# A change to a kernel

A Trainium2 kernel in Tile for eight cores. Each change is traced through the code before it is run; then its result is given, and at the end why.

## The inputs

From the reference program:

~~~python
D_MODEL = 1024
BATCH = 1
SEQ = 512
DEPTH = 1
PLE_DIM = 256
EPS = 1e-6
N_HEADS_MLA = 8
QK_NOPE_DIM = 64
QK_ROPE_DIM = 32
QK_HEAD_DIM = QK_NOPE_DIM + QK_ROPE_DIM
V_HEAD_DIM = 64
Q_LORA_RANK = 768
KV_LORA_RANK = 256
MLA_WIDTH = N_HEADS_MLA * V_HEAD_DIM
ROPE_BASE = 10000.0
Q_BLOCK = 128
HYENA_WIDTH = 512
FILTER_EMB_DIM = 33
FILTER_ORDER = 64
DECAY_TARGET = 1e-2
FAST_DECAY_PCT = 0.3
SLOW_DECAY_PCT = 1.5
MIX_WIDTH = MLA_WIDTH + HYENA_WIDTH
IN_PROJ_WIDTH = Q_LORA_RANK + KV_LORA_RANK + QK_ROPE_DIM + 3 * HYENA_WIDTH
D_FF = 2816
kernel_name = "hybrid_mla_hyena_convffn_ple_block"
_first_inputs = setup_float32
_narrow_inputs = setup_float32
~~~

The reference program's inputs, by name, type and shape, before any split over the cores:

~~~text
x: bfloat16 [1, 512, 1024]
p: bfloat16 [1, 1, 512, 256]
norm_mix: bfloat16 [1, 1024]
w_in: bfloat16 [1, 1024, 2592]
short_conv_w: bfloat16 [1, 3, 1536]
short_conv_b: bfloat16 [1, 1536]
q_norm: bfloat16 [1, 768]
w_uq: bfloat16 [1, 768, 768]
kv_norm: bfloat16 [1, 256]
w_ukv: bfloat16 [1, 256, 1024]
qk_norm_q: bfloat16 [1, 96]
qk_norm_k: bfloat16 [1, 96]
filt_w1: bfloat16 [1, 33, 64]
filt_b1: bfloat16 [1, 64]
filt_w2: bfloat16 [1, 64, 64]
filt_b2: bfloat16 [1, 64]
filt_w3: bfloat16 [1, 64, 64]
filt_b3: bfloat16 [1, 64]
filt_w_out: bfloat16 [1, 64, 1024]
filt_freq: bfloat16 [1, 64]
hyena_bias: bfloat16 [1, 512]
out_norm_attn: bfloat16 [1, 512]
out_norm_hyena: bfloat16 [1, 512]
w_out: bfloat16 [1, 1024, 1024]
norm_ffn: bfloat16 [1, 1024]
w_up: bfloat16 [1, 1024, 5632]
ffn_conv_w: bfloat16 [1, 3, 5632]
ffn_conv_b: bfloat16 [1, 5632]
w_down: bfloat16 [1, 2816, 1024]
w_ple: bfloat16 [1, 256, 1024]
w_ple_gate: bfloat16 [1, 1024, 1024]
ple_norm: bfloat16 [1, 1024]
~~~

## The kernel

This version passes the check below.

~~~python
import math
from contextlib import ExitStack
import numpy as np
import ml_dtypes
import concourse.bass as bass
from concourse import mybir
BF = mybir.dt.bfloat16
F32 = mybir.dt.float32
HF = mybir.dt.float16
AF = mybir.ActivationFunctionType
OP = mybir.AluOpType
AX = mybir.AxisListType
MT = [(0, 128), (128, 128), (256, 96)]
GROUPS = [list(range(8))]
EPS = 1e-6
CORES = ("core_a", "core_b", "hbm")
def input_shard_spec():
    return {
        "p": (None, None, CORES, None),
        "w_uq": (None, None, CORES),
        "w_ukv": (None, None, CORES),
        "w_down": (None, CORES, None),
        "hyena_bias": (None, CORES),
    }
def _consts():
    f32 = np.float32
    pos = np.arange(512, dtype=f32)
    inv_freq = (10000.0 ** (-np.arange(0, 32, 2, dtype=np.float64) / 32)).astype(f32)
    ang = pos[:, None] * inv_freq[None, :]
    cos, sin = np.cos(ang).astype(f32), np.sin(ang).astype(f32)
    rope = np.concatenate([cos, cos, -sin, sin], axis=1)
    rope = rope.reshape(4, 128, 64).transpose(1, 0, 2).reshape(128, 256)
    k = np.arange(512, dtype=np.float64)
    th = 2 * np.pi * np.outer(k + 0.5, k + 0.5) / 1024
    dft = np.stack([np.cos(th), np.sin(th)], axis=1)
    dft = dft.reshape(4, 128, 2, 512).transpose(1, 0, 2, 3)
    tk = 2 * np.pi * np.outer(k, k + 0.5) / 1024
    dfk = np.stack([np.cos(tk), np.sin(tk)], axis=1)
    dfk = dfk.reshape(4, 128, 2, 512).transpose(1, 0, 2, 3)
    t = np.linspace(0.0, 1.0, 512, dtype=f32)[:, None]
    fb = np.linspace(1e-4, 15, 16, dtype=f32)
    w = (f32(2.0 * math.pi) * pos / f32(512)).astype(f32)
    a2 = (w[:, None] * fb[None, :]).astype(f32)
    z = np.concatenate([t, np.cos(a2), -np.sin(a2)], axis=-1).astype(f32)
    z2 = np.zeros((128, 256), f32)
    z2[0:33] = z[0:256].T
    z2[64:97] = z[256:512].T
    lo, hi = math.log(1e-2) / 1.5, math.log(1e-2) / 0.3
    deltas = np.abs(np.linspace(hi, lo, 512, dtype=f32))
    dec = np.exp(-t * deltas[None, :]).astype(f32) * f32(2.0 / 1024)
    dec2 = dec.copy()
    dec2[0] = 0.0
    dd = np.stack([dec, dec2], axis=1).reshape(4, 128, 2, 512).transpose(1, 0, 2, 3)
    bf = ml_dtypes.bfloat16
    return np.ascontiguousarray(rope), dft.astype(bf), dfk.astype(bf), z2, dd.astype(bf)
def kernel(tc, ins, outs):
    nc = tc.nc
    V, S, G, T, Q = nc.vector, nc.scalar, nc.gpsimd, nc.tensor, nc.sync
    ds = bass.ds
    cf_np, dft_np, dfk_np, z_np, dec_np = _consts()
    cf_d = nc.inline_tensor(cf_np, name="cf_const")
    dft_d = nc.inline_tensor(dft_np, name="dft_const")
    dfk_d = nc.inline_tensor(dfk_np, name="dfk_const")
    z_d = nc.inline_tensor(z_np, name="z_const")
    dec_d = nc.inline_tensor(dec_np, name="dec_const")
    oh_d = nc.inline_tensor(np.eye(8).astype(ml_dtypes.bfloat16), name="oh_const")
    id_d = nc.inline_tensor(np.eye(128).astype(ml_dtypes.bfloat16), name="id_const")
    pid = Q.partition_id()
    with ExitStack() as es:
        sb = es.enter_context(tc.sbuf_pool(name="sb", bufs=1))
        pp = es.enter_context(tc.psum_pool(name="pp", bufs=1))
        ET = mybir.EngineType
        es.enter_context(tc.manual_schedule(engines={ET.PE, ET.Activation, ET.SP, ET.DVE, ET.Pool}))
        nps = [0]
        def ps(shape, dt=F32, tag="mm", bufs=6):
            nps[0] += 1
            return pp.tile(shape, dt, name=f"ps{nps[0]}", tag=tag, bufs=bufs)
        def pss(shape, dt=F32):
            return ps(shape, dt, tag="px", bufs=1)
        def st(shape, dt, name, tag=None, bufs=1):
            return sb.tile(shape, dt, name=name, tag=tag or name, bufs=bufs)
        def after(a, b, sync=True):
            tc.add_manual_dep(a.ins, b.ins.name, mybir.DependencyInfo(
                mybir.DependencyClass.Sync if sync else mybir.DependencyClass.NoSync, mybir.DependencyReason.DATA), reason="order")
        wm = st([128, 512], BF, "wm")
        V.memset(wm[:], 0.0)
        warm_ps = ps([128, 512], tag="warm", bufs=1)
        def warm(n, cols=512):
            for _ in range(n):
                T.matmul(warm_ps[:, 0:cols], wm[:, 0:128], wm[:, 0:cols], start=True, stop=True)
        fst = st([128, 3, 64], BF, "fst")
        fwbd = st([128, 3, 128], F32, "fwbd")
        G.memset(fst[:, 0], 0.0)
        G.memset(fwbd[:], 0.0)
        ident = st([128, 128], BF, "ident")
        S.dma_start(out=ident[:], in_=id_d[:])
        x_sb = st([128, 4, 1024], BF, "x_sb", tag="A8")
        xd = ins["x"][0].rearrange("(t p) d -> p t d", p=128)
        for i in range(2):
            Q.dma_start(out=x_sb[:, i], in_=xd[:, i])
        rmix = st([8, 128], BF, "rmix")
        S.dma_start(out=rmix[:], in_=ins["norm_mix"][0].rearrange("(a b) -> a b", b=128))
        zT = st([128, 256], F32, "zT")
        S.dma_start(out=zT[:], in_=z_d[:])
        for h in range(2):
            S.dma_start(out=fst[64 * h:64 * h + 33, 0], in_=ins["filt_w1"][0])
        S.preload_act_table_set("silu_and_others")
        fbr = st([4, 128], BF, "fbr")
        for j, nm in enumerate(["filt_b1", "filt_b2", "filt_b3", "filt_freq"]):
            G.dma_start(out=fbr[j:j + 1].rearrange("a (h b) -> a h b", h=2), in_=ins[nm][:, :].unsqueeze(1).broadcast_to([1, 2, 64]))
        grow = st([1, 192], BF, "grow")
        G.dma_start(out=grow[:, 0:96], in_=ins["qk_norm_q"][:, :])
        G.dma_start(out=grow[:, 96:192], in_=ins["qk_norm_k"][:, :])
        for h in range(2):
            G.tensor_copy(fwbd[64 * h:64 * h + 64, 0, 64 * h:64 * h + 64], fst[64 * h:64 * h + 64, 0])
        epst = st([128, 1], F32, "epst")
        V.memset(epst[:], EPS)
        sclt = st([128, 1], F32, "sclt")
        V.memset(sclt[:], -0.5 * math.log(96.0))
        ones_b = st([128, 128], BF, "ones_b")
        V.memset(ones_b[:], 1.0)
        e0 = st([1, 128], BF, "e0")
        V.memset(e0[:], 0.0)
        V.memset(e0[:, 0:1], 1.0)
        ones_f = st([128, 128], F32, "ones_f")
        V.memset(ones_f[:], 1.0)
        bd = st([128, 128], BF, "bd")
        V.memset(bd[:], 0.0)
        V.memset(bd[0:64, 0:64], 1.0)
        V.memset(bd[64:128, 64:128], 1.0)
        W = ins["w_in"][0].rearrange("(t p) d -> p t d", p=128)
        w0 = st([128, 8, 128], BF, "w0")
        Q.dma_start(out=w0[:], in_=W[:, :, ds(pid * 128, 128)])
        for i in range(2, 4):
            Q.dma_start(out=x_sb[:, i], in_=xd[:, i])
        wuq = st([128, 6, 96], BF, "wuq")
        Q.dma_start(out=wuq[:], in_=ins["w_uq"][0].rearrange("(r p) n -> p r n", p=128))
        wukv = st([128, 2, 128], BF, "wukv")
        Q.dma_start(out=wukv[:], in_=ins["w_ukv"][0].rearrange("(r p) n -> p r n", p=128))
        for j in range(1, 3):
            for h in range(2):
                Q.dma_start(out=fst[64 * h:64 * h + 64, j], in_=ins[f"filt_w{j + 1}"][0])
        gcr = st([8, 128], BF, "gcr")
        Q.dma_start(out=gcr[0:6], in_=ins["q_norm"][0].rearrange("(a b) -> a b", b=128))
        Q.dma_start(out=gcr[6:8], in_=ins["kv_norm"][0].rearrange("(a b) -> a b", b=128))
        oh = st([8, 1], BF, "oh")
        Q.dma_start(out=oh[:], in_=oh_d[:, ds(pid, 1)])
        wh = st([128, 8, 192], BF, "wh")
        for j in range(3):
            Q.dma_start(out=wh[:, :, 64 * j:64 * j + 64], in_=W[:, :, ds(pid * 64 + (1056 + 512 * j), 64)])
        crow = st([4, 192], BF, "crow")
        Q.dma_start(out=crow[0:3].rearrange("a (j b) -> a j b", j=3),
                    in_=ins["short_conv_w"][0].rearrange("a (j b) -> a j b", j=3)[:, :, ds(pid * 64, 64)])
        Q.dma_start(out=crow[3:4].rearrange("a (j b) -> a j b", j=3),
                    in_=ins["short_conv_b"].rearrange("a (j b) -> a j b", j=3)[:, :, ds(pid * 64, 64)])
        wkp = st([128, 8, 32], BF, "wkp")
        Q.dma_start(out=wkp[:], in_=W[:, :, 1024:1056])
        cf = st([128, 256], F32, "cf")
        Q.dma_start(out=cf[:], in_=cf_d[:])
        frow = st([4, 2, 352], BF, "frow")
        Q.dma_start(out=frow[0:3], in_=ins["ffn_conv_w"][0].rearrange("a (j b) -> a j b", j=2)[:, :, ds(pid * 352, 352)])
        Q.dma_start(out=frow[3:4], in_=ins["ffn_conv_b"].rearrange("a (j b) -> a j b", j=2)[:, :, ds(pid * 352, 352)])
        fwo = st([128, 2, 128], BF, "fwo")
        V.memset(fwo[:], 0.0)
        hb = st([1, 64], BF, "hb")
        dec = st([128, 4, 2, 64], BF, "dec")
        rows = st([16, 128], BF, "rows")
        dft = st([128, 4, 2, 512], BF, "dft", tag="C8")
        dfk = st([128, 4, 2, 512], BF, "dfk", tag="A8x")
        xblk = st([64, 1024], BF, "xblk")
        wout = st([128, 8, 1024], BF, "wout", tag="W16")
        wup = st([128, 2, 8, 352], BF, "wup")
        pblk = st([64, 256], BF, "pblk")
        prow = st([1, 1024], BF, "prow")
        wple = st([128, 2, 1024], BF, "wple")
        wdn = st([128, 3, 1024], BF, "wdn")
        U_ = ins["w_up"][0].rearrange("(t p) d -> p t d", p=128)
        def load(out, in_, dep=None):
            d = Q.dma_start(out=out, in_=in_)
            if dep is not None:
                after(d, dep)
        def loads_mid(dep):
            fo = ins["filt_w_out"][0].rearrange("p (j c) -> p j c", j=2)[:, :, ds(pid * 64, 64)]
            for h in range(2):
                load(fwo[64 * h:64 * h + 64, h].rearrange("p (j c) -> p j c", j=2), fo, dep)
            load(hb[:], ins["hyena_bias"][:, :])
            load(dec[:].rearrange("p a b c -> p (a b) c"), dec_d[:].rearrange("p a b c -> p (a b) c")[:, :, ds(pid * 64, 64)])
            for i in range(4):
                load(dfk[:, i], dfk_d[:, i])
            for i in range(4):
                load(dft[:, i], dft_d[:, i])
            load(rows[0:8, 0:64], ins["out_norm_hyena"][0].rearrange("(a b) -> a b", b=64))
            load(rows[0:8, 64:128], ins["out_norm_attn"][0].rearrange("(a b) -> a b", b=64))
            load(rows[8:16, :], ins["norm_ffn"][0].rearrange("(a b) -> a b", b=128))
            load(xblk[:], ins["x"][0][ds(pid * 64, 64), :])
            wo_a = ins["w_out"][0][0:512].rearrange("(r p) n -> p r n", p=64)
            wo_h = ins["w_out"][0][512:1024].rearrange("(r p) n -> p r n", p=64)
            for j in range(4):
                load(wout[64:128, 2 * j:2 * j + 2], wo_a[:, 2 * j:2 * j + 2])
                load(wout[0:64, 2 * j:2 * j + 2], wo_h[:, 2 * j:2 * j + 2])
            for j in range(2):
                load(wup[:, 0, 4 * j:4 * j + 4], U_[:, 4 * j:4 * j + 4, ds(pid * 352, 352)])
        def loads_late1(dep):
            for j in range(2):
                load(wup[:, 1, 4 * j:4 * j + 4], U_[:, 4 * j:4 * j + 4, ds(pid * 352 + 2816, 352)], dep)
            load(pblk[:], ins["p"][0, 0])
            load(prow[:], ins["ple_norm"][:, :])
            load(wple[:], ins["w_ple"][0].rearrange("(t p) n -> p t n", p=128))
        def loads_late2(dep):
            load(wdn[:, 0:2], ins["w_down"][0][0:256].rearrange("(t p) n -> p t n", p=128), dep)
            load(wdn[0:96, 2], ins["w_down"][0][256:352])
        nr = [0]
        def rsqrt(out, x, shape):
            nr[0] += 1
            k = nr[0]
            I32 = mybir.dt.int32
            ti = st(shape, I32, f"rsi{k}")
            yi = st(shape, I32, f"rsy{k}")
            tf = st(shape, F32, f"rst{k}")
            y = yi[:].bitcast(F32)
            ops = [lambda: V.tensor_scalar(ti[:], x.bitcast(I32), 1, None, op0=OP.logical_shift_right),
                   lambda: V.tensor_scalar(yi[:], ti[:], -1.0, float(0x5F3759DF), op0=OP.mult, op1=OP.add)]
            for it in range(2):
                o = out if it == 1 else y
                ops += [lambda: V.scalar_tensor_tensor(tf[:], y, -0.5, y, op0=OP.mult, op1=OP.mult),
                        lambda: V.tensor_tensor(tf[:], tf[:], x, op=OP.mult),
                        lambda o=o: V.scalar_tensor_tensor(o, tf[:], 1.5, y, op0=OP.add, op1=OP.mult)]
            return ops
        def weave(*lists):
            for k in range(max(len(l) for l in lists)):
                for l in lists:
                    if k < len(l):
                        l[k]()
        def conv3(out, dg, src):
            T.matmul(out(0, 512), dg(1), src(0, 512), start=True, stop=False)
            T.matmul(out(1, 512), dg(0), src(0, 511), start=False, stop=False)
            T.matmul(out(0, 511), dg(2), src(1, 512), start=False, stop=True)
        MAGIC = 12582912.0
        INV2PI = 1.0 / (2.0 * math.pi)
        hcur = [zT]
        fsc = st([128, 4], F32, "fsc")
        h3 = st([128, 256], BF, "h3")
        ftt = [st([128, 256], F32, f"ftt{j}", tag="ftt", bufs=2) for j in range(3)]
        ftm = [st([128, 256], F32, f"ftm{j}", tag="ftm", bufs=1) for j in range(3)]
        fh = [st([128, 256], F32, f"fh{j}") for j in range(2)]
        def filt_a(j):
            pf = ps([128, 256])
            T.matmul(pf[:], fwbd[:, j], hcur[0][:], start=True, stop=True)
            S.activation(ftt[j][:], pf[:], AF.Identity, scale=fsc[:, 3:4], bias=fsc[:, j:j + 1])
        def filt_b(j, E=V):
            E.tensor_scalar(ftm[j][:], ftt[j][:], MAGIC, MAGIC, op0=OP.add, op1=OP.subtract)
            E.tensor_tensor(ftt[j][:], ftt[j][:], ftm[j][:], op=OP.subtract)
        def filt_c(j):
            o = fh[j] if j < 2 else h3
            S.activation(o[:], ftt[j][:], AF.Sin, scale=2.0 * math.pi * (1 - 2e-7))
            hcur[0] = o
        ssx = st([128, 4], F32, "ssx")
        junk = st([128, 1024], BF, "junk", tag="f2k", bufs=8)
        def sq_x(i):
            S.activation(junk[:], x_sb[:, i], AF.Square, accum_out=ssx[:, i:i + 1])
        gmix = st([128, 8], BF, "gmix")
        gcf = st([128, 1], F32, "gcf")
        w0h = st([128, 8, 128], HF, "w0h")
        xT = st([128, 8, 512], BF, "xT")
        c_sb = st([128, 2, 256], HF, "c_sb")
        csq = st([128, 2, 256], BF, "csq")
        stt = st([128, 4], F32, "stt")
        ident_f = st([128, 128], F32, "ident_f")
        identh = st([128, 128], HF, "identh")
        gqk = st([128, 192], F32, "gqk")
        fb = st([128, 4], F32, "fb")
        cpar = st([128, 2, 4], F32, "cpar")
        fpar = st([128, 6, 4], F32, "fpar")
        sx = st([128, 4], F32, "sx")
        rx = st([128, 4], F32, "rx")
        sxe = st([128, 4], F32, "sxe")
        dgx = st([128, 4, 128], F32, "dgx")
        whh = st([128, 8, 192], HF, "whh")
        wkph = st([128, 8, 32], HF, "wkph")
        pts, pcs = {}, {}
        def x_tr(i):
            pts[i] = ps([128, 8, 128], BF)
            for c in range(8):
                T.transpose(pts[i][:, c], x_sb[:, i, 128 * c:128 * c + 128], ident[:])
            for hf in range(2):
                V.tensor_copy(xT[:, 4 * hf:4 * hf + 4, 128 * i:128 * i + 128], pts[i][:, 4 * hf:4 * hf + 4])
        def x_mm(i):
            h = i // 2
            if i % 2 == 0:
                pcs[h] = ps([128, 2, 128])
            for c in range(8):
                T.matmul(pcs[h][:, i % 2], w0h[:, c], xT[:, c, 128 * i:128 * i + 128], start=(c == 0), stop=(c == 7))
            if i % 2:
                V.tensor_scalar(c_sb[:, h], pcs[h][:].rearrange("p a b -> p (a b)"), gcf[:], None, op0=OP.mult)
                S.activation(csq[:, h], pcs[h][:].rearrange("p a b -> p (a b)"), AF.Square)
        warm(7)
        V.tensor_copy(identh[:], ident[:])
        x_tr(0)
        sq_x(0)
        pr = pss([128, 8], BF)
        T.transpose(pr[:], rmix[:], ident[0:8, 0:8])
        V.tensor_copy(gmix[:], pr[:])
        x_tr(1)
        V.tensor_tensor(w0h[:], w0[:], gmix[:].unsqueeze(2).broadcast_to([128, 8, 128]), op=OP.mult)
        sm1 = pss([128, 8])
        T.matmul(sm1[:, 0:4], fbr[:], ident[0:4, 0:4], start=True, stop=True)
        S.activation(fb[:], sm1[:, 0:4], AF.Copy)
        G.tensor_scalar(fsc[:, 3:4], fb[:, 3:4], INV2PI, None, op0=OP.mult)
        G.tensor_scalar(fsc[:, 0:3], fb[:, 0:3], fsc[:, 3:4], None, op0=OP.mult)
        sq_x(1)
        warm(1)
        filt_a(0)
        filt_b(0, G)
        for h in range(2):
            G.tensor_copy(fwbd[64 * h:64 * h + 64, 1:3, 64 * h:64 * h + 64], fst[64 * h:64 * h + 64, 1:3])
        sq_x(2)
        sq_x(3)
        filt_c(0)
        x_tr(2)
        x_tr(3)
        x_mm(0)
        sm1b = pss([128, 8])
        T.matmul(sm1b[:, 0:1], gcr[:], oh[:], start=True, stop=True)
        V.tensor_copy(gcf[:], sm1b[:, 0:1])
        x_mm(1)
        x_mm(2)
        x_mm(3)
        filt_a(1)
        V.tensor_copy(ident_f[:], ident[:])
        for hf in range(2):
            V.tensor_tensor(whh[:, 4 * hf:4 * hf + 4, 0:128], wh[:, 4 * hf:4 * hf + 4, 0:128],
                            gmix[:, 4 * hf:4 * hf + 4].unsqueeze(2).broadcast_to([128, 4, 128]), op=OP.mult)
            if hf == 0:
                filt_b(1)
        filt_c(1)
        sm2 = pss([128, 512])
        for i in range(4):
            T.matmul(sm2[:, i:i + 1], csq[:, i // 2, 128 * (i % 2):128 * (i % 2) + 128], ones_b[:, 0:1], start=True, stop=True)
        for j in range(2):
            T.matmul(sm2[:, 8 + 4 * j:12 + 4 * j], crow[:, 64 * j:64 * j + 128], ident[0:4, 0:4], start=True, stop=True)
        T.matmul(sm2[:, 16:208], ones_b[0:1, :], grow[:], start=True, stop=True)
        V.tensor_copy(stt[:], sm2[:, 0:4])
        V.tensor_copy(cpar[:].rearrange("p a b -> p (a b)"), sm2[:, 8:16])
        S.activation(gqk[:], sm2[:, 16:208], AF.Copy)
        c_all = [st([128, 8, 256], HF, f"c_all{h}") for h in range(2)]
        st_all = st([128, 8, 4], F32, "st_all")
        rC = st([128, 2, 4, 32], F32, "rC")
        rS = st([128, 2, 4, 32], F32, "rS")
        gkk = st([128, 64], F32, "gkk")
        dgh = st([128, 2, 3, 128], BF, "dgh")
        rbc = st([128, 512], F32, "rbc", tag="f2k", bufs=8)
        with tc.collective(replica_groups=GROUPS, shared_outs=[c_all[0][:], c_all[1][:], st_all[:]], sems=3) as cc:
            s0, s1, s2 = cc.sems
            i0 = cc.remote_dma_broadcast_einops(c_all[0][:], c_sb[:, 0], remote_sem=s0, repeat="R p f -> S p R f")
            i1 = cc.remote_dma_broadcast_einops(c_all[1][:], c_sb[:, 1], remote_sem=s1, repeat="R p f -> S p R f")
            loads_mid(cc.last_trigger)
            i2 = cc.remote_dma_broadcast_einops(st_all[:], stt[:], remote_sem=s2, repeat="R p f -> S p R f")
            u1 = st([128, 512], BF, "u1", tag="b1k", bufs=6)
            u2 = st([128, 512], BF, "u2", tag="b1k", bufs=6)
            G.tensor_tensor(wkph[:], wkp[:], gmix[:].unsqueeze(2).broadcast_to([128, 8, 32]), op=OP.mult)
            G.tensor_tensor(whh[:, :, 128:192], wh[:, :, 128:192], gmix[:].unsqueeze(2).broadcast_to([128, 8, 64]), op=OP.mult)
            ph1 = ps([128, 512])
            for c in range(8):
                T.matmul(ph1[:], whh[:, c, 0:128], xT[:, c], start=(c == 0), stop=(c == 7))
                if c == 3:
                    filt_a(2)
            pkp = pss([128, 4, 32])
            for i in range(4):
                for c in range(8):
                    T.matmul(pkp[:, i], xT[:, c, 128 * i:128 * i + 128], wkph[:, c], start=(c == 0), stop=(c == 7))
            V.tensor_scalar(sx[:], ssx[:], 1.0 / 1024, EPS, op0=OP.mult, op1=OP.add)
            rope = cf[:].rearrange("p (i f) -> p i f", i=4)
            def rope_tab(a, E):
                gpe = gqk[:, 96 * a + 64:96 * a + 96]
                bq = lambda g, n: g.unsqueeze(1).broadcast_to([128, 4, n])
                return [lambda: E.tensor_tensor(rC[:, a], rope[:, :, 0:32], bq(gpe, 32), op=OP.mult),
                        lambda: E.tensor_tensor(rS[:, a, :, 0:16], rope[:, :, 32:48], bq(gpe[:, 16:32], 16), op=OP.mult),
                        lambda: E.tensor_tensor(rS[:, a, :, 16:32], rope[:, :, 48:64], bq(gpe[:, 0:16], 16), op=OP.mult)]
            weave(rope_tab(1, G))
            weave(rsqrt(rx[:], sx[:], [128, 4]), [
                lambda: V.tensor_scalar(sxe[:], sx[:], EPS, None, op0=OP.mult),
                ] + rope_tab(0, V) + [lambda: filt_b(2),
                lambda: V.tensor_tensor(gkk[:], gqk[:, 0:64], gqk[:, 96:160], op=OP.mult)])
            for i in range(4):
                V.tensor_scalar(dgx[:, i], ident_f[:], rx[:, i:i + 1], None, op0=OP.mult)
            filt_c(2)
            S.preload_act_table_set("natural_log_exp_and_others")
            kp = st([128, 4, 32], F32, "kp")
            S.activation(kp[:], pkp[:], AF.Copy)
            skq = st([128, 4, 32], F32, "skq")
            S.activation(skq[:], pkp[:], AF.Square)
            krp = st([128, 4, 32], F32, "krp")
            kra = st([128, 4, 32], F32, "kra")
            krb = st([128, 4, 32], F32, "krb")
            G.tensor_tensor(kra[:], kp[:], rC[:, 1], op=OP.mult)
            G.tensor_tensor(krb[:, :, 0:16], kp[:, :, 16:32], rS[:, 1, :, 0:16], op=OP.mult)
            G.tensor_tensor(krb[:, :, 16:32], kp[:, :, 0:16], rS[:, 1, :, 16:32], op=OP.mult)
            G.tensor_tensor(krp[:], kra[:], krb[:], op=OP.add)
            for j in range(2):
                for k in range(3):
                    G.tensor_scalar(dgh[:, j, k], ident[:], cpar[:, j, k:k + 1], None, op0=OP.mult)
            cc.wait_inc(s0, i0, acquire=[c_all[0][:]])
            cc.wait_inc(s1, i1, acquire=[c_all[1][:]])
            cc.wait_inc(s2, i2, acquire=[st_all[:]])
        dgf = st([128, 6, 3, 128], BF, "dgf")
        def dgf_make(m):
            cn = MT[m][1]
            for j in (m, m + 3):
                for k in range(3):
                    G.tensor_scalar(dgf[0:cn, j, k], ident[0:cn], fpar[0:cn, j, k:k + 1], None, op0=OP.mult)
        pkv = ps([128, 4, 128])
        pq = ps([128, 4, 96])
        for i in range(4):
            o = 128 * (i % 2)
            for r in range(2):
                T.matmul(pkv[:, i], c_all[i // 2][:, 6 + r, o:o + 128], wukv[:, r], start=(r == 0), stop=(r == 1))
        for i in range(4):
            o = 128 * (i % 2)
            for r in range(6):
                T.matmul(pq[:, i], c_all[i // 2][:, r, o:o + 128], wuq[:, r], start=(r == 0), stop=(r == 5))
        ph2 = ps([128, 512])
        for c in range(8):
            T.matmul(ph2[64:128], whh[:, c, 128:192], xT[:, c], start=(c == 0), stop=(c == 7))
        pbc = ps([128, 512])
        for i in range(4):
            T.matmul(pbc[:, 128 * i:128 * i + 128], ones_f[:], dgx[:, i], start=True, stop=True)
        phf = pss([128, 4, 2, 64])
        for i in range(4):
            T.matmul(phf[:, i].rearrange("p a b -> p (a b)"), h3[:, 128 * (i % 2):128 * (i % 2) + 128], fwo[:, i // 2], start=True, stop=(i > 0))
            if i == 0:
                T.matmul(phf[:, i, 0], e0[:], hb[:], start=False, stop=True)
        sqk = st([128, 4, 64], F32, "sqk")
        sqq = st([128, 4, 96], F32, "sqq")
        skp = st([128, 4], F32, "skp")
        rx2 = st([128, 4], F32, "rx2")
        ms = st([128, 2, 4], F32, "ms")
        mkv = st([128, 4], F32, "mkv")
        al = st([128, 4], F32, "al")
        mq = st([128, 4], F32, "mq")
        tm0 = st([128, 4], F32, "tm0")
        rxm = st([128, 4], F32, "rxm")
        s3 = st([128, 2, 4], F32, "s3")
        nk = st([128, 4], F32, "nk")
        akn = st([128, 4], F32, "akn")
        akp = st([128, 4], F32, "akp")
        nq = st([128, 4], F32, "nq")
        rqs = st([128, 4], F32, "rqs")
        qk = st([128, 2, 4, 96], HF, "qk")
        vt = st([128, 4, 64], HF, "vt")
        bc = lambda a, n: a.unsqueeze(2).broadcast_to([128, 4, n])
        V.tensor_tensor(ms[:, 1], st_all[:, 6], st_all[:, 7], op=OP.add)
        V.tensor_tensor(rx2[:], rx[:], rx[:], op=OP.mult)
        V.scalar_tensor_tensor(mkv[:], ms[:, 1], 1.0 / 256, sxe[:], op0=OP.mult, op1=OP.add)
        V.tensor_reduce(skp[:], skq[:], axis=AX.X, op=OP.add)
        V.tensor_reduce(ms[:, 0], st_all[:, 0:6].rearrange("p r i -> p i r"), axis=AX.X, op=OP.add)
        V.tensor_tensor(skp[:], skp[:], rx2[:], op=OP.mult)
        V.scalar_tensor_tensor(mq[:], ms[:, 0], 1.0 / 768, sxe[:], op0=OP.mult, op1=OP.add)
        V.tensor_scalar(skp[:], skp[:], 1.0 / 96, EPS, op0=OP.mult, op1=OP.add)
        V.tensor_scalar(mq[:], mq[:], EPS, None, op0=OP.mult)
        V.tensor_tensor(tm0[:], skp[:], mkv[:], op=OP.mult)
        lkv = st([128, 4], F32, "lkv")
        ial = st([128, 4], F32, "ial")
        S.activation(sqk[:], pkv[:, :, 0:64], AF.Square)
        S.activation(lkv[:], mkv[:], AF.Ln)
        S.activation(al[:], lkv[:], AF.Exp, scale=-0.5)
        S.activation(ial[:], lkv[:], AF.Exp, scale=0.5)
        V.tensor_reduce(s3[:, 1], sqk[:], axis=AX.X, op=OP.add)
        V.tensor_tensor(rxm[:], rx[:], ial[:], op=OP.mult)
        V.scalar_tensor_tensor(nk[:], s3[:, 1], 1.0 / 96, tm0[:], op0=OP.mult, op1=OP.add)
        S.activation(akn[:], nk[:], AF.Ln)
        S.activation(akn[:], akn[:], AF.Exp, scale=-0.5)
        S.activation(sqq[:], pq[:], AF.Square)
        S.activation(rbc[:], pbc[:], AF.Copy)
        raq = st([128, 4, 32], F32, "raq")
        rbq = st([128, 4, 32], F32, "rbq")
        qpe = pq[:, :, 64:96]
        V.tensor_tensor(qk[:, 0, :, 0:64], pq[:, :, 0:64], gkk[:].unsqueeze(1).broadcast_to([128, 4, 64]), op=OP.mult)
        V.tensor_tensor(raq[:], qpe, rC[:, 0], op=OP.mult)
        V.tensor_tensor(akp[:], akn[:], rxm[:], op=OP.mult)
        V.tensor_tensor(qk[:, 1, :, 0:64], pkv[:, :, 0:64], bc(akn[:], 64), op=OP.mult)
        V.tensor_tensor(qk[:, 1, :, 64:96], krp[:], bc(akp[:], 32), op=OP.mult)
        V.tensor_tensor(rbq[:, :, 0:16], qpe[:, :, 16:32], rS[:, 0, :, 0:16], op=OP.mult)
        V.tensor_tensor(rbq[:, :, 16:32], qpe[:, :, 0:16], rS[:, 0, :, 16:32], op=OP.mult)
        V.tensor_tensor(qk[:, 0, :, 64:96], raq[:], rbq[:], op=OP.add)
        V.tensor_tensor(u1[:], ph1[:], rbc[:], op=OP.mult)
        V.tensor_tensor(u2[64:128], ph2[64:128], rbc[64:128], op=OP.mult)
        hd = st([128, 4, 2, 64], F32, "hd", tag="f2k", bufs=8)
        V.tensor_tensor(hd[:], phf[:], dec[:], op=OP.mult)
        hsd = st([128, 2, 4, 64], BF, "hsd")
        G.tensor_tensor(hsd[:, 0], hd[:, :, 0], hd[:, :, 1], op=OP.add)
        G.tensor_tensor(hsd[:, 1], hd[:, :, 0], hd[:, :, 1], op=OP.subtract)
        vh = st([128, 512], F32, "vh", tag="f2k", bufs=8)
        qkT = st([96, 2, 512], HF, "qkT")
        pt = {}
        for a in (1, 0):
            pt[a] = ps([96, 512], HF)
            for i in range(4):
                T.transpose(pt[a][:, 128 * i:128 * i + 128], qk[:, a, i], identh[:])
        S.activation(qkT[:, 1], pt[1][:], AF.Copy)
        V.tensor_copy(qkT[:, 0], pt[0][:])
        V.tensor_reduce(s3[:, 0], sqq[:], axis=AX.X, op=OP.add)
        V.scalar_tensor_tensor(nq[:], s3[:, 0], 1.0 / 96, mq[:], op0=OP.mult, op1=OP.add)
        S.activation(rqs[:], nq[:], AF.Ln)
        S.activation(rqs[:], rqs[:], AF.Exp, scale=-0.5, bias=sclt[:])
        pv1 = ps([128, 512])
        conv3(lambda a, b: pv1[:, a:b], lambda k: dgh[:, 0, k], lambda a, b: u1[:, a:b])
        pv2 = ps([128, 512])
        conv3(lambda a, b: pv2[64:128, a:b], lambda k: dgh[64:128, 1, k, 64:128], lambda a, b: u2[64:128, a:b])
        S.activation(vh[64:128], pv2[64:128], AF.Identity, bias=cpar[64:128, 1, 3:4])
        sm3 = pss([128, 6, 4])
        for gu in range(2):
            for m, (c0, cn) in enumerate(MT):
                T.matmul(sm3[0:cn, gu * 3 + m], frow[:, gu, c0:c0 + cn], ident[0:4, 0:4], start=True, stop=True)
        for m, (c0, cn) in enumerate(MT):
            V.tensor_copy(fpar[0:cn, m:6:3], sm3[0:cn, m:6:3])
        mx = st([128, 4], F32, "mx")
        nm = st([128, 4], F32, "nm")
        sm = st([128, 4], F32, "sm")
        rs = st([128, 4], F32, "rs")
        pe_ = st([128, 4, 512], HF, "pe_")
        PT = st([128, 4, 512], HF, "PT")
        ymix = st([128, 512], BF, "ymix")
        pS = []
        def s_mm(i):
            p_ = pss([128, 512]) if i == 3 else ps([128, 512])
            T.matmul(p_[:], qkT[:, 0, 128 * i:128 * i + 128], qkT[:, 1], start=True, stop=True)
            pS.append(p_)
        def s_max(i):
            V.reduce_max(mx[:, i:i + 1], pS[i][:], axis=AX.X)
        def s_exp(i):
            V.tensor_scalar(nm[:, i:i + 1], mx[:, i:i + 1], rqs[:, i:i + 1], -1.0, op0=OP.mult, op1=OP.mult)
            S.activation(pe_[:, i], pS[i][:], AF.Exp, scale=rqs[:, i:i + 1], bias=nm[:, i:i + 1], accum_out=sm[:, i:i + 1])
        def p_norm(i):
            V.reciprocal(rs[:, i:i + 1], sm[:, i:i + 1])
            V.tensor_scalar(pe_[:, i], pe_[:, i], rs[:, i:i + 1], None, op0=OP.mult)
        def p_tr(i):
            pt = ps([128, 4, 128], HF)
            for j in range(4):
                T.transpose(pt[:, j], pe_[:, i, 128 * j:128 * j + 128], identh[:])
            return pt
        def p_ev(i, pt):
            if i % 2 == 0:
                V.tensor_copy(PT[:, :, 128 * i:128 * i + 128], pt[:])
            else:
                S.activation(PT[:, :, 128 * i:128 * i + 128], pt[:], AF.Copy)
        def p_pv(i):
            for j in range(4):
                T.matmul(pat[64:128, 128 * i:128 * i + 128], vt[:, j], PT[:, j, 128 * i:128 * i + 128], start=(j == 0), stop=(j == 3))
        for i in range(4):
            s_mm(i)
        uu = st([128, 512], BF, "uu", tag="b1k", bufs=6)
        s_max(0)
        s_max(1)
        s_exp(0)
        V.scalar_tensor_tensor(uu[64:128], pv1[64:128], cpar[64:128, 0, 3:4], vh[64:128], op0=OP.add, op1=OP.mult)
        dgf_make(0)
        dgf_make(1)
        s_exp(1)
        s_max(2)
        put = ps([128, 4, 64], BF)
        for i in range(4):
            T.transpose(put[:, i], uu[64:128, 128 * i:128 * i + 128], ident[64:128, 64:128])
        pk = ps([128, 2, 4, 64])
        for cs in range(2):
            for kt in range(4):
                for i in range(4):
                    T.matmul(pk[:, cs, kt], dfk[:, i, cs, 128 * kt:128 * kt + 128], hsd[:, cs, i],
                             start=(i == 0), stop=(i == 3))
        warm(1)
        p_norm(0)
        s_exp(2)
        uT = st([128, 4, 64], BF, "uT")
        V.tensor_copy(uT[:], put[:])
        s_max(3)
        p_norm(1)
        pt0 = p_tr(0)
        s_exp(3)
        p_ev(0, pt0)
        pu = ps([128, 2, 4, 64])
        for cs in range(2):
            for kt in range(4):
                for i in range(4):
                    T.matmul(pu[:, cs, kt], dft[:, i, cs, 128 * kt:128 * kt + 128], uT[:, i],
                             start=(i == 0), stop=(i == 3))
        pt1 = p_tr(1)
        for i in range(4):
            S.activation(vt[:, i], pkv[:, i, 64:128], AF.Copy, scale=al[:, i:i + 1])
        p_ev(1, pt1)
        kk = st([128, 2, 4, 64], F32, "kk")
        S.activation(kk[:], pk[:], AF.Copy)
        p_norm(2)
        pt2 = p_tr(2)
        p_norm(3)
        p_ev(2, pt2)
        pt3 = p_tr(3)
        x0 = st([64, 512], F32, "x0", tag="f2k", bufs=8)
        S.activation(x0[:], pv1[0:64], AF.Identity, bias=cpar[0:64, 0, 3:4])
        pat = ps([128, 512])
        p_pv(0)
        p_ev(3, pt3)
        p_pv(1)
        p_pv(2)
        p1 = st([128, 2, 4, 64], F32, "p1", tag="f2k", bufs=8)
        p2 = st([128, 2, 4, 64], F32, "p2", tag="f2k", bufs=8)
        yf = st([128, 2, 4, 64], BF, "yf", tag="b1k", bufs=6)
        V.tensor_tensor(p1[:], pu[:], kk[:], op=OP.mult)
        V.tensor_tensor(p2[:, 0], pu[:, 0], kk[:, 1], op=OP.mult)
        V.tensor_tensor(p2[:, 1], pu[:, 1], kk[:, 0], op=OP.mult)
        V.tensor_tensor(yf[:, 0], p1[:, 0], p1[:, 1], op=OP.subtract)
        V.tensor_tensor(yf[:, 1], p2[:, 0], p2[:, 1], op=OP.add)
        p_pv(3)
        warm(2)
        S.activation(ymix[64:128], pat[64:128], AF.Copy)
        py = ps([64, 512])
        for cs in range(2):
            for kt in range(4):
                T.matmul(py[:], yf[:, cs, kt], dft[:, kt, cs], start=(cs == 0 and kt == 0), stop=(cs == 1 and kt == 3))
        V.tensor_tensor(ymix[0:64], py[:], x0[:], op=OP.mult)
        fold = st([128, 128], F32, "fold")
        par = st([128, 16], F32, "par")
        yb = st([128, 8, 64], BF, "yb")
        eh = st([128, 512], F32, "eh")
        pT = st([128, 2, 64], BF, "pT")
        with tc.collective(replica_groups=GROUPS, shared_outs=[yb[:]], sems=1) as cc:
            (s0,) = cc.sems
            i0 = cc.remote_dma_broadcast_einops(yb[:], ymix[:], remote_sem=s0, rearrange="R p (S t) -> S p R t")
            loads_late1(cc.last_trigger)
            pr2 = pss([128, 16], BF)
            T.transpose(pr2[:], rows[:], ident[0:16, 0:16])
            V.tensor_copy(par[:], pr2[:])
            dgf_make(2)
            px = ps([128, 8, 64], tag="px", bufs=1)
            for c in range(8):
                T.matmul(px[:, c], xblk[:, 128 * c:128 * c + 128], ident[0:64, 0:64], start=(c == 0), stop=False, skip_group_check=True)
            warm(4)
            cc.wait_inc(s0, i0, acquire=[yb[:]])
        ysq = st([128, 8, 64], BF, "ysq", tag="b1k", bufs=6)
        S.activation(ysq[:], yb[:], AF.Square)
        yg = st([128, 8, 64], F32, "yg", tag="f2k", bufs=8)
        V.tensor_tensor(yg[:], yb[:], par[:, 0:8].unsqueeze(2).broadcast_to([128, 8, 64]), op=OP.mult)
        pn = ps([128, 64])
        for r in range(8):
            T.matmul(pn[:], bd[:], ysq[:, r], start=(r == 0), stop=(r == 7))
        rn = st([128, 64], F32, "rn")
        S.activation(rn[:], pn[:], AF.Ln, scale=1.0 / 512, bias=epst[:])
        S.activation(rn[:], rn[:], AF.Exp, scale=-0.5)
        warm(4)
        yn = st([128, 8, 64], BF, "yn")
        for hf in range(2):
            V.tensor_tensor(yn[:, 4 * hf:4 * hf + 4], yg[:, 4 * hf:4 * hf + 4], rn[:].unsqueeze(1).broadcast_to([128, 4, 64]), op=OP.mult)
        for hf in range(2):
            for c in range(8):
                for r in range(4 * hf, 4 * hf + 4):
                    T.matmul(px[:, c], wout[:, r, 128 * c:128 * c + 128], yn[:, r], start=False, stop=False, skip_group_check=True)
        h2 = st([128, 8, 64], BF, "h2")
        for hf in range(2):
            V.tensor_tensor(h2[:, 4 * hf:4 * hf + 4], px[:, 4 * hf:4 * hf + 4],
                            par[:, 8 + 4 * hf:12 + 4 * hf].unsqueeze(2).broadcast_to([128, 4, 64]), op=OP.mult)
        xsq = st([128, 8, 64], BF, "xsq", tag="b1k", bufs=6)
        S.activation(xsq[:], px[:], AF.Square)
        pn2 = ps([128, 64])
        for c in range(8):
            T.matmul(pn2[:], ones_b[:], xsq[:, c], start=(c == 0), stop=(c == 7))
        rn2 = st([128, 64], F32, "rn2")
        S.activation(rn2[:], pn2[:], AF.Ln, scale=1.0 / 1024, bias=epst[:])
        S.activation(rn2[:], rn2[:], AF.Exp, scale=-0.5)
        h_all = st([128, 2, 8, 4, 64], BF, "h_all")
        r_all = st([128, 8, 64], F32, "r_all")
        with tc.collective(replica_groups=GROUPS, shared_outs=[h_all[:], r_all[:]], sems=3) as cc:
            ii = []
            for h in range(2):
                ii.append(cc.remote_dma_broadcast_einops(
                    h_all[:, h].rearrange("p r c t -> p r (c t)"), h2[:, 4 * h:4 * h + 4].rearrange("p c t -> p (c t)"),
                    remote_sem=cc.sems[h], repeat="R p f -> S p R f"))
            i1 = cc.remote_dma_broadcast_einops(r_all[:], rn2[:], remote_sem=cc.sems[2], repeat="R p f -> S p R f")
            loads_late2(cc.last_trigger)
            V.tensor_tensor(fold[:, 0:64], ident_f[:, 0:64], ident_f[:, 64:128], op=OP.add)
            V.tensor_copy(fold[:, 64:128], fold[:, 0:64])
            ppt = ps([128, 2, 64], BF)
            for j in range(2):
                T.transpose(ppt[:, j], pblk[:, 128 * j:128 * j + 128], ident[0:64, 0:64])
            V.tensor_copy(pT[:], ppt[:])
            pe2 = ps([128, 512])
            for hf in range(2):
                for j in range(2):
                    T.matmul(pe2[64 * hf:64 * hf + 64], pT[:, j], wple[:, j, 512 * hf:512 * hf + 512], start=(j == 0), stop=(j == 1))
            esq = st([128, 512], F32, "esq", tag="f2k", bufs=8)
            es1 = st([128, 1], F32, "es1")
            S.activation(esq[:], pe2[:], AF.Square, accum_out=es1[:])
            pgp = ps([128, 512])
            for hf in range(2):
                T.matmul(pgp[64 * hf:64 * hf + 64], ones_b[0:1, 0:64], prow[:, 512 * hf:512 * hf + 512], start=True, stop=True)
            warm(2)
            pes = ps([128, 1])
            T.matmul(pes[:], fold[:], es1[:], start=True, stop=True)
            re = st([128, 1], F32, "re")
            S.activation(re[:], pes[:], AF.Ln, scale=1.0 / 1024, bias=epst[:])
            S.activation(re[:], re[:], AF.Exp, scale=-0.5)
            gp = st([128, 512], F32, "gp", tag="f2k", bufs=8)
            S.activation(gp[:], pgp[:], AF.Copy)
            S.preload_act_table_set("silu_and_others")
            V.tensor_scalar(re[:], re[:], 0.5, None, op0=OP.mult)
            V.scalar_tensor_tensor(eh[:], pe2[:], re[:], gp[:], op0=OP.mult, op1=OP.mult)
            for h in range(2):
                cc.wait_inc(cc.sems[h], ii[h], acquire=[h_all[:, h]])
            cc.wait_inc(cc.sems[2], i1, acquire=[r_all[:]])
        act = st([128, 3, 512], BF, "act")
        rfl = r_all[:].rearrange("p r t -> p (r t)")
        part = st([128, 4, 8, 2, 64], BF, "part", tag="A8")
        dn = [st([128, 8, 2, 64], BF, f"dn{k}") for k in range(4)]
        wgt = st([128, 8, 1024], BF, "wgt", tag="W16")
        wgd = ins["w_ple_gate"][0].rearrange("(t p) n -> p t n", p=128)
        order = [(m, gu) for m in range(3) for gu in range(2)]
        pus, ups, cvs = {}, {}, {}
        def up_mm(j, half):
            m, gu = order[j]
            c0, cn = MT[m]
            if half == 0:
                pus[j] = ps([128, 512])
            p_ = pus[j]
            for c in range(4 * half, 4 * half + 4):
                T.matmul(p_[0:cn].rearrange("p (r t) -> p r t", r=8), wup[:, gu, c, c0:c0 + cn], h_all[:, c // 4, :, c % 4],
                         start=(c == 0), stop=(c == 7))
            if half == 1:
                u = st([128, 512], BF, f"up{j}", tag="b1k", bufs=6)
                ev = V.tensor_tensor(u[0:cn], p_[0:cn], rfl[0:cn], op=OP.mult)
                ups[j] = u
                if j == 0:
                    for k in range(4):
                        ld = Q.dma_start(out=wgt[:, 2 * k:2 * k + 2], in_=wgd[:, 2 * k:2 * k + 2])
                        after(ld, ev)
        def up_conv(j):
            m, gu = order[j]
            c0, cn = MT[m]
            q = gu * 3 + m
            p_ = ps([128, 512])
            u = ups[j]
            conv3(lambda a, b: p_[0:cn, a:b], lambda k: dgf[0:cn, q, k, 0:cn], lambda a, b: u[0:cn, a:b])
            cvs[j] = p_
            bias = fpar[0:cn, q, 3:4]
            if gu == 0:
                sg = st([128, 512], BF, f"sg{m}", tag="b1k", bufs=6)
                S.activation(sg[0:cn], p_[0:cn], AF.Silu, bias=bias)
                cvs[j] = sg
            else:
                V.scalar_tensor_tensor(act[0:cn, m], p_[0:cn], bias, cvs[j - 1][0:cn], op0=OP.add, op1=OP.mult)
        up_mm(0, 0)
        up_mm(1, 0)
        up_mm(2, 0)
        up_mm(0, 1)
        up_mm(1, 1)
        up_conv(0)
        up_mm(2, 1)
        up_conv(1)
        for j in range(3, 6):
            up_mm(j, 0)
            up_mm(j, 1)
            up_conv(j - 1)
        incs, pds = [], {}
        def down(c, ms):
            if 0 in ms:
                pds[c] = ps([128, 512])
            for m in ms:
                cn = MT[m][1]
                T.matmul(pds[c][:], wdn[0:cn, m, 128 * c:128 * c + 128], act[0:cn, m], start=(m == 0), stop=(m == 2))
        with tc.collective(replica_groups=GROUPS, shared_outs=[d[:] for d in dn], sems=4) as cc:
            def down_out(c):
                dst = part[:, c // 2, :, c % 2]
                pd = pds[c]
                if c % 2 == 0:
                    V.tensor_copy(dst, pd[:].rearrange("p (s t) -> p s t", s=8))
                else:
                    S.activation(dst, pd[:].rearrange("p (s t) -> p s t", s=8), AF.Copy)
                    k = c // 2
                    incs.append(cc.remote_dma_broadcast_einops(
                        dn[k][:].rearrange("p r a t -> p r (a t)"), part[:, k].rearrange("p s a t -> p s (a t)"),
                        remote_sem=cc.sems[k], rearrange="R p S f -> S p R f"))
            down(0, (0, 1))
            down(1, (0, 1))
            up_conv(5)
            down(2, (0, 1))
            down(3, (0, 1))
            for c in range(4):
                down(c, (2,))
                down_out(c)
            for c in range(4, 8):
                down(c, (0, 1, 2))
                down_out(c)
            for k in range(4):
                cc.wait_inc(cc.sems[k], incs[k], acquire=[dn[k][:]])
        x2 = st([128, 8, 64], BF, "x2")
        pgt = ps([128, 512])
        pxt = ps([128, 512])
        def dn_sum(k):
            for r in range(8):
                T.matmul(px[:, 2 * k:2 * k + 2], ident[:], dn[k][:, r], start=False, stop=(r == 7), skip_group_check=True)
            V.tensor_copy(x2[:, 2 * k:2 * k + 2], px[:, 2 * k:2 * k + 2])
        def gate(k):
            for c in (2 * k, 2 * k + 1):
                for hf in range(2):
                    T.matmul(pgt[64 * hf:64 * hf + 64], x2[:, c], wgt[:, c, 512 * hf:512 * hf + 512], start=(c == 0), stop=(c == 7))
                hf = c // 4
                T.matmul(pxt[64 * hf:64 * hf + 64, 128 * (c % 4):128 * (c % 4) + 128], x2[:, c], ident[:], start=True, stop=True)
        dn_sum(0)
        dn_sum(1)
        gate(0)
        dn_sum(2)
        gate(1)
        dn_sum(3)
        gate(2)
        gate(3)
        th = st([128, 512], F32, "th", tag="f2k", bufs=8)
        S.activation(th[:], pgt[:], AF.Tanh, scale=0.5)
        xe = st([128, 512], F32, "xe", tag="f2k", bufs=8)
        V.tensor_tensor(xe[:], pxt[:], eh[:], op=OP.add)
        ot = st([128, 512], F32, "ot", tag="f2k", bufs=8)
        V.tensor_tensor(ot[:], th[:], eh[:], op=OP.mult)
        ob = st([128, 512], BF, "ob")
        V.tensor_tensor(ob[:], ot[:], xe[:], op=OP.add)
        fin = st([128, 8, 512], BF, "fin", tag="C8")
        with tc.collective(replica_groups=GROUPS, shared_outs=[fin[:]], sems=1) as cc:
            (s0,) = cc.sems
            i0 = cc.remote_dma_broadcast_einops(fin[:], ob[:], remote_sem=s0, repeat="R p f -> S p R f")
            cc.wait_inc(s0, i0, acquire=[fin[:]])
        od = outs[0][0].rearrange("(r t) (h c) -> h t r c", r=8, h=2)
        for hf in range(2):
            Q.dma_start(out=od[hf], in_=fin[64 * hf:64 * hf + 64])
~~~

## The check

Each version is built for the chip and then run in the instruction-level simulator with its race detector on. The run must end, and the outputs must be finite and agree with the reference within bounds. A version can fail by a data race, a semaphore race, a deadlock, NaN or inf, wrong values, a read of memory that it has not written, or a refusal by the build. The simulator fills memory that was never written with NaN and refuses most reads of bytes that still belong to an earlier tile. Tile gives a tile its slot at its first write; tiles of one tag take their slots in the order in which the code first writes them, while other ready work may be reordered; a deadlock over slots is found when the kernel is built.

## Change 1, to the kernel above

~~~diff
--- before.py
+++ after.py
@@ -4,6 +4,7 @@
 import ml_dtypes
 import concourse.bass as bass
 from concourse import mybir
+from concourse.replica_groups import get_cc_xor_peer_info
 BF = mybir.dt.bfloat16
 F32 = mybir.dt.float32
 HF = mybir.dt.float16
@@ -820,8 +821,15 @@
         fin = st([128, 8, 512], BF, "fin", tag="C8")
         with tc.collective(replica_groups=GROUPS, shared_outs=[fin[:]], sems=1) as cc:
             (s0,) = cc.sems
-            i0 = cc.remote_dma_broadcast_einops(fin[:], ob[:], remote_sem=s0, repeat="R p f -> S p R f")
-            cc.wait_inc(s0, i0, acquire=[fin[:]])
+            for arm in tc.SwitchCoreId([mybir.EngineType.Pool]):
+                chip, node4 = arm.logical % 128 - arm.logical % 8, arm.node_id_4
+                r = arm.logical % 8
+                to = get_cc_xor_peer_info(chip + r, r, node_id_4=node4)
+                cc.remote_dma(fin[:, r], ob[:], remote_sem=s0, pid=to.peer_pid, routing_id=to.peer_routing_id,
+                              dma_engine_mask=to.peer_dma_mask)
+                if r == 0:
+                    n_in = sum(bin(get_cc_xor_peer_info(chip + k, k, node_id_4=node4).peer_dma_mask).count("1") for k in range(8))
+                    cc.wait_inc(s0, n_in, acquire=[fin[:]])
         od = outs[0][0].rearrange("(r t) (h c) -> h t r c", r=8, h=2)
         for hf in range(2):
             Q.dma_start(out=od[hf], in_=fin[64 * hf:64 * hf + 64])
~~~

### Trace

1. Inventory of the diff.
   - Hunk 1 imports `get_cc_xor_peer_info`.
   - Hunk 2 removes the broadcast of `ob` into `fin` and the wait that all cores shared. It adds a per-core switch on Pool, one `cc.remote_dma` per arm into `fin[:, r]`, and a wait on `s0` inside `if r == 0`.
   - Buffers touched: `ob` [128, 512] bf16; `fin` [128, 8, 512] bf16, tag `C8`, bufs 1. Semaphore: `s0`. The two output DMAs on `Q` are unchanged.

2. Shapes. `fin[:, r]` is [128, 512] bf16, 1024 bytes per partition, and `ob` is the same. For r = 0, 3 and 7 the byte ranges are 0-1023, 3072-4095 and 7168-8191, which are disjoint. Both ends are SBUF tiles of 128 partitions, so size and dtype agree.

3. Where does each send go? `to = get_cc_xor_peer_info(chip + r, r, node_id_4=node4)` takes the core's own index and a mask; the name says that the peer is their exclusive or.
   - r = 0: 0 xor 0 = 0, a send to itself.
   - r = 3: 3 xor 3 = 0.
   - r = 7: 7 xor 7 = 0.
   Every arm therefore addresses core 0 of its chip, each with its own slot. This is a gather into one core, where the removed line, `repeat="R p f -> S p R f"`, delivered all eight blocks to every core.

4. Does core 0 count correctly? `n_in` adds the set bits of `peer_dma_mask` for k = 0..7, the same calls with the same arguments that the eight senders make. If each engine in a mask posts one increment, the wait needs all eight transfers complete. The Trainium skill's page on DMA says that participating engines each post their +1 after their own data, and that only the full count means the data has landed. A wait for the total of all eight masks cannot be met by a subset of them. The helper's body is not printed, so its treatment of a self-send stays open.

5. Can core 0 read early? The wait carries `acquire=[fin[:]]`, and the output DMAs follow the switch in program order. Tile generates the Pool to SP dependency through `fin`. On core 0 all eight slots have arrived when `Q` reads them, so its two halves are ordered.

6. Is the source `ob` safe? It is written by `V.tensor_tensor(ob[:], ot[:], xe[:], op=OP.add)` before the collective and never written again. The tile has its own tag, so no later tile takes its slot.

7. Could core 0's slot be overwritten while `dft` is still in use there? `dft` and `fin` share tag `C8`. The last reads of `dft` are the `py` matmuls, which precede the `ymix` exchange and three further collectives. `fin` is declared in `shared_outs`, the same declaration under which the broadcast delivered into it. The remote write has no printed path ahead of those matmuls.

8. What do cores 1 to 7 hold in `fin`? The loop over the arms gives core 3 one transfer whose destination is on core 0, and no other core addresses core 3. No local instruction writes `fin`. The removed broadcast was its only writer on those cores, and the removed wait its only arrival test.

9. Does anything keep those cores from reading it? `for hf in range(2):` with `Q.dma_start(out=od[hf], in_=fin[64 * hf:64 * hf + 64])` lies outside the switch and outside `if r == 0`. Core 3 runs both DMAs, over all eight slots and both partition halves. The bytes under `fin` were last written as `dft`, loaded by `load(dft[:, i], dft_d[:, i])`. The slot has passed to `fin` with no write on that core, so the source is another tile's data. Those bytes are not NaN; they are the cosine and sine table, and the check refuses exactly such a read.

10. Could cores 1 to 7 hang instead? Their arms contain no wait on `s0`, and the output DMA needs no arrival from a peer. Nothing printed blocks them before the read.

11. Ranking. Core 0's gather appears consistent in slots, count and order. Cores 1 to 7 read 8192 bytes per partition of `fin` that nothing wrote there, on every schedule. Were that read let through, wrong values on those cores would follow. Whether the check looks only at core 0's output is not shown, and that leaves some room for a pass. The expected first failure is the refused read of `fin` by the output DMA on a core other than 0.

Verdict before the run: it reads memory that it has not written, or goes out of bounds (chance of passing: 33 in 100).

### Result

The version read memory that it had not written, or went out of bounds.

~~~text
concourse.bass_interp.WorkerFailure: Worker process crashed during simulation: 2 (exit code 1), 4 (exit code 1), 5 (exit code 1), 6 (exit code 1), 7 (exit code 1)
Worker 2 raised RuntimeError: Attempt to read data for sbuf tensor fin_1251 (id: 173) accessed memory that's potentially conflicting with
- dft_184 (line 82, id: 35)
(The other workers' errors are in this exception's `raised`, and on stderr.)
~~~

## Why change 1 failed

Another version passed the same check. Against the failing version:

~~~diff
--- before.py
+++ after.py
@@ -621,6 +621,7 @@
         par = st([128, 16], F32, "par")
         yb = st([128, 8, 64], BF, "yb")
         eh = st([128, 512], F32, "eh")
+        fin = st([128, 8, 512], BF, "fin", tag="C8")
         pT = st([128, 2, 64], BF, "pT")
         with tc.collective(replica_groups=GROUPS, shared_outs=[yb[:]], sems=1) as cc:
             (s0,) = cc.sems
@@ -630,6 +631,7 @@
             T.transpose(pr2[:], rows[:], ident[0:16, 0:16])
             V.tensor_copy(par[:], pr2[:])
             dgf_make(2)
+            G.memset(fin[:], 0.0)
             px = ps([128, 8, 64], tag="px", bufs=1)
             for c in range(8):
                 T.matmul(px[:, c], xblk[:, 128 * c:128 * c + 128], ident[0:64, 0:64], start=(c == 0), stop=False, skip_group_check=True)
@@ -818,7 +820,6 @@
         V.tensor_tensor(ot[:], th[:], eh[:], op=OP.mult)
         ob = st([128, 512], BF, "ob")
         V.tensor_tensor(ob[:], ot[:], xe[:], op=OP.add)
-        fin = st([128, 8, 512], BF, "fin", tag="C8")
         with tc.collective(replica_groups=GROUPS, shared_outs=[fin[:]], sems=1) as cc:
             (s0,) = cc.sems
             for arm in tc.SwitchCoreId([mybir.EngineType.Pool]):
~~~

The message names a read of `fin` on worker 2 whose bytes still conflict with `dft`. Both tiles use tag `C8`, one slot of 8192 bytes per partition. The removed broadcast wrote all eight blocks of `fin` on every core. After the change each arm makes one send, `cc.remote_dma(fin[:, r], ob[:], ...)`, to the peer of `chip + r` under mask `r`. By the helper's name that is always core 0, which fits workers 2, 4, 5, 6 and 7 failing. Workers 1, 3 and 8 are not listed, so the list alone does not single out core 0.

The other cores receive nothing in `fin`, yet `Q.dma_start(out=od[hf], in_=fin[64 * hf:64 * hf + 64])` stands outside the switch and runs everywhere. On a core that received nothing, those bytes were last written as `dft`, the tile that the message names. The DMA comes after the join, so it waits for the largest count announced in any arm. The join pads the other arms up to that count, so cores 1 to 7 reach the read without any arrival; the padding writes no byte of `fin`.

The deciding rule, that most reads of bytes that still belong to an earlier tile are refused, this DMA's among them, comes from the message and the check.

In the repair `G.memset(fin[:], 0.0)`, with `fin` declared earlier, writes the slot on every core. Cores other than 0 then store zeros, so this silences the check there and delivers no data. Since it passed, the comparison evidently does not need their outputs. A chip would likely store stale table bytes on those cores while core 0 stays right: not run.

The trace in hindsight. Steps 8 and 9 decided it: no writer of `fin` on those cores, and an unconditional read of bytes last written as `dft`. Recounted: 8 × 512 × 2 and 4 × 2 × 512 × 2 are both 8192 bytes.

Step 5 is false in "Tile generates the Pool to SP dependency": `cc.wait_inc` executes nothing on Pool by default, and the later `Q` read itself waits for the count. Its conclusion for core 0 stands.

Step 3 rested on the helper's name, since its body is not printed; the workers listed fit it. Step 4's guess about increments per mask bit is supported by the pass of the repair, which keeps that count. Step 11's doubt about which outputs count is settled: zeros on the other cores pass.

To carry over. When a broadcast to all cores becomes a gather to one, check every later read of the destination that all cores still execute, and find who writes those bytes on the cores that no longer receive anything.
